# A change to a kernel

A Trainium2 kernel in raw Bass. Each change is traced through the code before it is run; then its result is given, and at the end why.

## The inputs

From the reference program:

~~~python
D_MODEL = 1024
BATCH = 1
SEQ = 512
DEPTH = 1
DEC_BATCH = 1
DEC_SEQ = 64
PAST_LEN = 512
CHUNK = 64
SB_HEAD_DIM = 64
SB_HEADS = D_MODEL // 128
SB_WIDTH = SB_HEADS * SB_HEAD_DIM
SB_QBLOCK = 128
LRU_WIDTH = D_MODEL // 2
LRU_BLOCKS = 8
LRU_BLOCK_DIM = LRU_WIDTH // LRU_BLOCKS
LRU_C = 8.0
CONV_W = 4
SSM_INNER = D_MODEL // 2
SSM_HEAD_DIM = 64
SSM_HEADS = SSM_INNER // SSM_HEAD_DIM
SSM_GROUPS = 2
SSM_HPG = SSM_HEADS // SSM_GROUPS
SSM_STATE = 128
SSM_CONV_DIM = SSM_INNER + 2 * SSM_GROUPS * SSM_STATE
MIX_WIDTH = SB_WIDTH + LRU_WIDTH + SSM_INNER
N_BRANCH = 3
IN_SPLITS = (SB_WIDTH, 2 * SB_WIDTH, 3 * SB_WIDTH,
             3 * SB_WIDTH + LRU_WIDTH, 3 * SB_WIDTH + 2 * LRU_WIDTH,
             3 * SB_WIDTH + 2 * LRU_WIDTH + SSM_INNER,
             3 * SB_WIDTH + 2 * LRU_WIDTH + SSM_INNER + SSM_CONV_DIM)
IN_PROJ_WIDTH = IN_SPLITS[-1] + SSM_HEADS
N_EXPERT_GROUPS = 4
EXPERTS_PER_GROUP = 8
N_EXPERTS = N_EXPERT_GROUPS * EXPERTS_PER_GROUP
~~~

The reference program's inputs, by name, type and shape:

~~~text
x_prompt: float32 [1, 512, 1024]
x_sample: float32 [1, 64, 1024]
cache_sb_k: float32 [1, 1, 512, 8, 64]
cache_sb_v: float32 [1, 1, 512, 8, 64]
state_lru_conv: float32 [1, 1, 3, 512]
state_lru_h: float32 [1, 1, 512]
state_ssm_conv: float32 [1, 1, 3, 1024]
state_ssm_h: float32 [1, 1, 8, 64, 128]
g_mix: float32 [1, 1024]
w_in: float32 [1, 1024, 4104]
w_gate: float32 [1, 1024, 3072]
b_gate: float32 [1, 3072]
w_branch_out: float32 [1, 1536, 1024]
w_out: float32 [1, 1024, 1024]
lru_conv_w: float32 [1, 4, 512]
lru_conv_b: float32 [1, 512]
lru_w_a: float32 [1, 8, 64, 64]
lru_b_a: float32 [1, 512]
lru_w_x: float32 [1, 8, 64, 64]
lru_b_x: float32 [1, 512]
lru_lambda: float32 [1, 512]
ssm_conv_w: float32 [1, 4, 1024]
ssm_conv_b: float32 [1, 1024]
ssm_dt_bias: float32 [1, 8]
ssm_a_log: float32 [1, 8]
ssm_d: float32 [1, 8]
ssm_norm_g: float32 [1, 512]
g_ffn: float32 [1, 1024]
w_router_group: float32 [1, 1024, 4]
b_router_group: float32 [1, 4]
w_router_expert: float32 [1, 1024, 32]
b_router_expert: float32 [1, 32]
w_expert_gate: float32 [1, 32, 1024, 512]
w_expert_up: float32 [1, 32, 1024, 512]
w_expert_down: float32 [1, 32, 512, 1024]
g_final: float32 [1024]
~~~

## The kernel

This version passes the check below. Parts that the changes do not touch are left out, as marked.

~~~python
from contextlib import ExitStack
import concourse.bass as bass
from concourse import mybir
F32 = mybir.dt.float32
F32R = mybir.dt.float32r
I32 = mybir.dt.int32
U32 = mybir.dt.uint32
ALU = mybir.AluOpType
ACT = mybir.ActivationFunctionType
AXX = mybir.AxisListType.X
P = 128
D = 1024
SEQ = 512
DEC = 64
PAST = 512
T = SEQ + DEC
HALF = T // 2
KD = D // P
TT = [(t * P, P) for t in range(SEQ // P)] + [(SEQ, DEC)]
NT = len(TT)
HEADS = 8
HD = 64
PAIRS = HEADS // 2
KB = SEQ // P
W = 512
WT = W // P
# ... lines 27 to 33 left out
SAMP = SEQ + GAP
# ... lines 35 to 42 left out
NE = NG * EPG
# ... lines 44 to 50 left out
NPC = EPAIRS + OPAIRS
# ... lines 52 to 57 left out
    PAR[_name] = _n
    _n += _k
# ... lines 60 to 66 stand in the diff
TOK0 = 1024
UNITS = [("v",)] + [("in", 512 + P * i) for i in range(4)] + [("in", P * i) for i in range(4)]
# ... lines 69 to 78 left out
OUTU = len(UNITS)
# ... lines 80 to 86 stand in the diff
    ITEMS += [("q", _c, h, 5 + _c, 0) for h in range(2)]
ITEMS += [("dt", 0, h, None, 0) for h in range(2)]
MIX0 = len(ITEMS)
# ... lines 90 to 98 left out
for _b in range(3):
    for _c in range(KD):
        for _h in range(2):
            ITEMS += [("g", _c, _h, UIX[("gate", _b * D + _c * P)], 0, _b),
                      ("b", _c, _h, UIX[("branch", _b, _c // 2)], _c % 2, _b)]
OUT0 = len(ITEMS)
# ... lines 105 to 110 stand in the diff
FIRST_OF, LAST_OF = {}, {}
for _i, _it in enumerate(ITEMS):
    for _u in ((_it[3], _it[3] + 1) if _it[0] in "zo" else (_it[3],)):
        FIRST_OF.setdefault(_u, _i)
# ... lines 115 to 121 stand in the diff
_arrived = [1, 1, 1, 1]
# ... lines 123 to 129 left out
    elif _u in (26, 28, OUTU + 1, OUTU + 3):
# ... lines 131 to 143 left out
SPLITS = sorted(SPLIT_AT, key=lambda u: (SPLIT_AT[u], u))
SPLIT_NO = {u: NVP + n for n, u in enumerate(SPLITS)}
# ... lines 146 to 154 stand in the diff
def att_at(u):
    return (7 * u) // 4
JOBS = {}
def job(item, *what):
    JOBS.setdefault(item, []).append((what[0], what[1:]))
# ... lines 160 to 170 stand in the diff
    job(IDX[("q", 0, 0)] + 2 + _i, "keys_out", _i)
# ... lines 172 to 193 left out
for _t in range(NT):
# ... lines 195 to 208 left out
for _t, _s in enumerate((34, 40, 48, 56, 63)):
# ... lines 210 to 216 left out
for _t in range(NT - 1):
# ... lines 218 to 231 left out
_e = OUT0 + 4 * NT
# ... lines 233 to 238 left out
NMIX = 2 + NT
# ... lines 240 to 243 left out
def trunk_and_experts(nc, a, o):
    ctx = ExitStack()
    with ctx:
# ... lines 247 to 254 left out
        cut = [0]
# ... lines 256 to 259 left out
        def at(off, *dims):
            n = 1
            for d in dims:
                n *= d
            v = arena[:, off:off + n]
            if len(dims) == 2:
                v = v.rearrange("p (a b) -> p a b", a=dims[0])
            if len(dims) == 3:
                v = v.rearrange("p (a b c) -> p a b c", a=dims[0], b=dims[1])
            return v
        def region(name, off, n, dt=F32R):
            return nc.alloc_sbuf_tensor_at(name, [P, n], dt, offset=arena_at + 4 * off)[:, :]
        ident, u_incl, u_strict, neg_l, neg_ones, ones, att_mask, ssd_mask = (
# ... lines 273 to 277 left out
        small = take(SMALL)
        gains_mix = region("gains_mix", take(KD), KD, F32)
        w_dt_off = take(KD * 8)
        w_dt = at(w_dt_off, KD, 8)
        h_off = take(NT * D)
        h = at(h_off, NT, D)
        merged_off = take(KD * T)
# ... lines 285 to 292 left out
        rest_r = [ring_r[:, 2 * s] for s in range(NSLOT)]
        high_r = [ring_r[:, 2 * s + 1] for s in range(NSLOT)]
        v_raw = ring[:, 0:4096].rearrange("p (k n) -> p k n", k=KD)
        v_rest = ring_flat[:, 0:4096].rearrange("p (k n) -> p k n", k=KD)
        v_high = ring_flat[:, 4096:8192].rearrange("p (k n) -> p k n", k=KD)
        front = cut[0]
        early_off = front + 2 * KD * T + WT * T
# ... lines 300 to 305 left out
        def pair_r(s, part, k):
            v = ring_r if s < NSLOT else early_r
            s %= NSLOT
            return v[:, 2 * s + part:2 * s + part + 3:2, k, :]
        def two_tiles(name, off, dt):
            return [region(f"{name}{j}", off + 2 * T * j, 2 * T, dt).rearrange("p (k t) -> p k t", k=2)
                    for j in range(KD // 2)]
# ... lines 313 to 318 stand in the diff
        u_rest_r = region("u_rest_r", h_off, KD * T).rearrange("p (k t) -> p k t", k=KD)
        q2_off = take(2 * PAIRS * T)
        q2 = at(q2_off, PAIRS, T)
# ... lines 322 to 329 left out
        z2 = at(z2_off, NT, W)
# ... lines 331 to 343 left out
        q3_off = q2_off + PAIRS * T
        sum_high, sum_rest = (region(name, q3_off + 1024 * j, 1024).rearrange("p (e n) -> p e n", e=2)
                              for j, name in enumerate(("sum_high", "sum_rest")))
# ... lines 347 to 352 stand in the diff
        st_a = at(xconv_off + 2048, P)
# ... lines 354 to 356 left out
        dtT = at(z2_off + 1536, T)
        assert xc_off + NT * D <= z2_off + 512
        cut[0] = tmp
# ... lines 360 to 382 left out
        def mixed(name, off, dt):
            return region(name, off, WT * T, dt).rearrange("p (k t) -> p k t", k=WT)
# ... lines 385 to 390 stand in the diff
        w_d_last = at(wexp_off, 2 * (DE // P), D)
        cut[0] = front + 24576
# ... lines 393 to 428 left out
        cut[0] = merged_off
# ... lines 430 to 446 left out
        cs = [small]
        def tiny(*dims):
            n = 1
            for d in dims:
                n *= d
# ... lines 452 to 458 stand in the diff
        dt_sb = sp_x[:, 0:40].rearrange("p (t h) -> p t h", t=NT)
        a_exp = tiny(8)
        dA = tiny(NT, 8)
# ... lines 462 to 465 left out
        cd = tiny(8)
        ssy = tiny(2)
        rsy = tiny(2)
# ... lines 469 to 476 stand in the diff
        rev = tiny(NE)
        iota_f = tiny(NE)
        tok_id = tiny(NT).bitcast(I32)
# ... lines 480 to 489 left out
        pj = ps("pj", [P, 2, 512])
# ... lines 491 to 494 left out
        ms = ps("ms", [P, 512])
        def add_bank(k):
            return (pj, zb)[k % NBANK // 2][:, k % 2, :]
        def last_bank(k):
# ... lines 499 to 505 stand in the diff
            lru_mu lru_h ob_r hs_ps hs_r td_r dec_ps acs_r d_r ea_r em_r e_r m_r xdt_r xdd_r tz_r mix_ps
            hcd_r h_r y0_r y1_r y2_r yg_r ssy_r vy_r sy_r yn_r yt_ps oc_r so_ps so_r so_out v_out tl_out
# ... lines 508 to 510 left out
        S = {n: sem(n) for n in names}
# ... lines 512 to 515 left out
        unit_in = [sem(f"unit_in{s}") for s in range(NSLOT)]
        unit_in += [sem("out_in")] * NSLOT
        unit_in += unit_in[1:3]
        def drained(n):
            e, v = DRAINED[n]
            return S["pj_act"] if e == 0 else S["pj_dve"], v
        def wait_drained(eng, n):
            s, v = drained(n)
            eng.wait_ge(s, v)
# ... lines 525 to 535 left out
        def tw_cols(t):
            o0, n = TT[t]
            lo = o0 if t < NT - 1 else SAMP
# ... lines 539 to 541 left out
        def _(sp):
            def reload_x(t):
                o0, n = TT[t]
                src = a["x_prompt"][0, o0:o0 + n, :] if t < NT - 1 else a["x_sample"][0]
                sp.dma_start(h[0:n, t, :], src).then_inc(x_in[t], 16)
            for t, (o0, n) in enumerate(TT):
                src = a["x_prompt"][0, o0:o0 + n, :] if t < NT - 1 else a["x_sample"][0]
# ... lines 549 to 556 stand in the diff
                    continue
                if u == 3:
                    sp.wait_ge(unit_in[1], 16)
                    sp.wait_ge(unit_in[2], 16)
                    sp.dma_start(kp_raw, a["cache_sb_k"][0, 0].rearrange("(b p) h d -> p b (h d)", p=P)
                                 ).then_inc(S["kp_in"], 16)
                    sp.dma_start(vp_sb, a["cache_sb_v"][0, 0].rearrange("(b p) h d -> p b (h d)", p=P)
                                 ).then_inc(S["vp_in"], 16)
                if BEFORE[u] is not None:
                    sp.wait_ge(S["pj_full"], LAST_OF[BEFORE[u]] + 1)
                if u == OUT_EARLY:
                    sp.wait_ge(S["mix_rest"], 2 + NT)
                    sp.wait_ge(S["pj_full"], MIX1 + 8 * KD)
                    sp.wait_ge(S["so_out"], 32)
                    sp.wait_ge(S["tl_out"], 16 * 6)
                if u == OUTU + 2:
                    sp.wait_ge(S["pj_full"], IDX[("g", KD - 1, 1, 2)] + 1)
                    reload_x(0)
                if unit[0] == "branch":
                    src = a["w_branch_out"][0, unit[1] * W:(unit[1] + 1) * W, 256 * unit[2]:256 * unit[2] + 256]
                    dst = (raw4 if unit[1] else ring4)[SLOT[u]]
                else:
                    w = a[{"in": "w_in", "gate": "w_gate", "out": "w_out"}[unit[0]]]
                    src = w[0, :, unit[1]:unit[1] + P]
                    dst = raw[SLOT[u]]
# ... lines 582 to 584 left out
            def load(kind, i, first, second, turn=0):
                name, dst, used, before, arrived = {
# ... lines 587 to 593 left out
                for j, w in enumerate((first, second)):
                    half = dst[:, k * j:k * (j + 1), :].rearrange("p k f -> p (k f)").unsqueeze(1)
# ... lines 596 to 640 left out
            for t, (o0, n) in enumerate(TT):
                sp.wait_ge(S["fin_r"], t + 1)
                dst = o["y_p"][0, o0:o0 + n, :] if t < NT - 1 else o["y_s"][0]
# ... lines 644 to 651 left out
        def _(pe):
# ... lines 653 to 655 left out
            def params(_):
                pe.wait_ge(S["consts"], 7)
# ... lines 658 to 660 left out
                pe.transpose(oa[:, 0:NST], st_b[0:NST, :], ident[0:NST, 0:NST]).then_inc(S["pe_par"], 1)
            def x_turn(t):
                n = TT[t][1]
                z = zz[t % 2]
                if t == 0:
                    pe.wait_ge(S["consts"], 1)
                pe.wait_ge(S["xn_r"], t + 1)
                if t >= 2:
                    pe.wait_ge(S["ut_u"], t - 1)
                for k in range(KD):
                    m = pe.transpose(z[:, k // 4, (k % 4) * P:(k % 4) * P + n], x0[0:n, t, k * P:(k + 1) * P],
                                     ident[0:n, 0:n])
                m.then_inc(S["xt_ps"], 1)
            def product(out, left, right, k, last=KD):
# ... lines 675 to 680 stand in the diff
                if n >= 2:
# ... lines 682 to 690 stand in the diff
                bank = pj[:, n % 2, :]
                if kind == "b":
                    br = it[5]
                    if hh == 0 and c == 0:
                        pe.wait_ge(*[(S["o_out"], PAIRS + 1), (S["mix_rest"], 2), (S["mix_rest"], 2 + NT)][br])
                    m_cols = slice(ct * P, (ct + 1) * P)
                    for k in range(WT):
# ... lines 698 to 700 left out
                        else:
                            m = product(bank[:, 0:HALF], (ring_r4[:, 2 * s + 1, k, m_cols], ring_r4[:, 2 * s, k, m_cols]),
                                        (out_high[br][:, k, cols], out_rest[br][:, k, cols]), k, WT)
                elif kind == "o":
                    o0, rows_n = TT[c]
# ... lines 706 to 736 stand in the diff
                                    (u_high_r[:, k, cols], u_rest_r[:, k, cols]), k)
                m.then_inc(S["pj_full"], 1)
            def past_keys(i):
                if i == 0:
                    pe.wait_ge(S["kp_in"], 16)
                    pe.wait_ge(S["ut_r"], NT)
# ... lines 743 to 746 left out
            def keys_out(t):
                o0, n = TT[t]
                z = [oa, ms][t % 2]
                if t == 0:
                    pe.wait_ge(S["par_up"], 3)
                    wait_drained(pe, IDX[("k", WT - 1, 1)])
# ... lines 753 to 757 left out
            def dt_turn(_):
# ... lines 759 to 765 stand in the diff
                z = zz[u % 2]
                if u == 0:
                    wait_drained(pe, IDX[("q", WT - 1, 1)])
                    wait_drained(pe, IDX[("k", WT - 1, 1)])
# ... lines 770 to 815 left out
            def att_values(u):
# ... lines 817 to 823 stand in the diff
                if kind == "p":
# ... lines 825 to 850 left out
            def ssm_turn(t):
                lo, n = tw_cols(t)
# ... lines 853 to 873 left out
            def ssd_decay(c):
# ... lines 875 to 888 left out
                lo, _ = tw_cols(c)
# ... lines 890 to 893 left out
            def ssd_mix(c):
                o0, n = TT[c]
                lo, _ = tw_cols(c)
# ... lines 897 to 1068 left out
            def ranks(t):
                pe.wait_ge(S["route_in"], t + 1 if t < NT - 1 else NT + 1)
                cols = slice(t * NE, (t + 1) * NE)
# ... lines 1072 to 1076 left out
            def table(lo, hi):
# ... lines 1078 to 1081 left out
                if hi == NT:
                    m.then_inc(S["route_ps"], 1)
            def weights(_):
                pe.wait_ge(S["route_in"], NT + 3)
# ... lines 1086 to 1088 left out
                m.then_inc(S["route_ps"], 1)
            def over_tables():
                pe.wait_ge(S["route_in"], NT + 4)
# ... lines 1092 to 1094 left out
                                      stop=c == 2 * NT - 1)
                m.then_inc(S["route_ps"], 1)
# ... lines 1097 to 1105 stand in the diff
                    if name in steps:
# ... lines 1107 to 1109 left out
            pe.wait_ge(S["routed"], 2)
# ... lines 1111 to 1114 left out
            pe.wait_ge(S["routed"], 3)
# ... lines 1116 to 1136 left out
        def _(act):
            act.dma_start(st_a[0:KD, :], a["g_mix"][0].rearrange("(r p) -> r p", p=P)).then_inc(S["gmix_in"], 16)
            def x_norm(t):
# ... lines 1140 to 1145 left out
            def gain_up():
                act.wait_ge(S["pe_par"], 1)
                act.activation(gains_mix, ms[:, 0:KD], ACT.Copy).then_inc(S["par_up"], 1)
            def u_split(t):
                o0, n = TT[t]
# ... lines 1151 to 1159 stand in the diff
                act.activation(high_r[s], raw[s], ACT.Copy).then_inc(S["high_r"], 1)
            def merged_split(c, hh):
                v = slice(hh * HALF, (hh + 1) * HALF)
                act.wait_ge(S["gm_r"], 2 * KD + 2 * c + hh + 1)
                act.activation(merged_high[c // 2][:, c % 2, v], merged[c // 2][:, c % 2, v], ACT.Copy
                               ).then_inc(S["mix_high"], 1)
            def mix_split(br, i):
                k, cols = mix_part(br, i)
                act.wait_ge(*((S["ob_r"], WT) if br == 1 else (S["oc_r"], i + 1)))
                if br == 2 and i == 0:
                    act.wait_ge(S["pj_full"], MIX1 + 4 * KD)
                act.activation(out_high[br][:, k, cols], out_mix[br][:, k, cols], ACT.Copy).then_inc(S["mix_high"], 1)
            def params(_):
# ... lines 1173 to 1186 stand in the diff
                bank = pj[:, n % 2, :]
                lo = hh * HALF
                if kind == "q":
# ... lines 1190 to 1196 stand in the diff
                        act.wait_ge(ko_out[0], 16 * 3)
                        act.wait_ge(ko_out[1], 16 * 2)
                        act.wait_ge(S["dt_ps"], 1)
                    m = act.activation(z2[0:r, t, 256 * c:256 * (c + 1)], bank[0:r, 0:256], ACT.Copy, scale=0.5)
# ... lines 1201 to 1207 stand in the diff
                    if j < 2 and hh == 0:
# ... lines 1209 to 1222 left out
                elif kind == "g":
# ... lines 1224 to 1229 left out
                        wait_drained(act, n - 3)
# ... lines 1231 to 1242 stand in the diff
                if t == 0:
# ... lines 1244 to 1246 left out
                act.activation(ko[t % 2][0:n, :], [oa, ms][t % 2][0:n, :], ACT.Copy).then_inc(S["ko_r"], 1)
                act.wait_ge(S["ko_r"], t + 1)
                dst = o["k_p"][0, 0, o0:o0 + n] if t < NT - 1 else o["k_s"][0, 0]
                act.dma_start(dst.rearrange("s h d -> s (h d)"), ko[t % 2][0:n, :]).then_inc(ko_out[t % 2], 16)
# ... lines 1251 to 1294 left out
            def both(z):
# ... lines 1296 to 1394 left out
            def expert_pair(i, spare, ahead=True, before=True, over=None):
# ... lines 1396 to 1399 left out
                for q, done in enumerate(("down_a", "down_b")):
# ... lines 1401 to 1403 left out
                    half = slice(q * 512, (q + 1) * 512)
# ... lines 1405 to 1430 left out
            steps = {f.__name__: f for f in (keys_out, att_scores, att_after, att_values, silu, state_in,
                                             ssm_turn, lru, lru_scan, ssd_decay, ssd_exp, ssd_norm, tails_turn,
                                             state_out, ffn_norm, ffn_turn, split, mix_split, merged_split, params,
# ... lines 1434 to 1449 stand in the diff
                        steps[name](*args)
# ... lines 1451 to 1456 left out
            act.wait_ge(S["routed"], 3)
# ... lines 1458 to 1477 left out
        def _(dve):
            links = [0]
            def link(ins):
                links[0] += 1
                ins.then_inc(S["dve_c"], 1)
                dve.wait_ge(S["dve_c"], links[0])
            def x_norm(t):
# ... lines 1485 to 1492 left out
            def x_turn(t):
                o0, n = TT[t]
                z = zz[t % 2]
                dve.wait_ge(S["xt_ps"], t + 1)
                if t == 0:
                    dve.wait_ge(S["par_up"], 1)
                for b in range(2):
                    m = dve.tensor_tensor(u_rest[:, 4 * b:4 * b + 4, o0:o0 + n],
                                          z[:, b, :].rearrange("p (k l) -> p k l", k=4)[:, :, 0:n],
                                          bc(gains_mix[:, 4 * b:4 * b + 4].unsqueeze(2), P, 4, n), ALU.mult)
                m.then_inc(S["ut_u"], 1)
            def u_split(t):
                o0, n = TT[t]
                dve.wait_ge(S["ut_h"], t + 1)
                v = slice(o0, o0 + n)
# ... lines 1508 to 1516 stand in the diff
                dve.wait_ge(S["high_r"], SPLIT_NO[u] + 1)
                dve.tensor_tensor(rest_r[s], raw[s], high_r[s], ALU.subtract).then_inc(S["rest_r"], 1)
            def merged_split(c, hh):
                v = slice(hh * HALF, (hh + 1) * HALF)
                dve.wait_ge(S["mix_high"], NMIX + 2 * c + hh + 1)
                dve.tensor_tensor(merged_rest[c // 2][:, c % 2, v], merged[c // 2][:, c % 2, v],
                                  merged_high[c // 2][:, c % 2, v], ALU.subtract).then_inc(S["mix_rest"], 1)
            def mix_split(br, i):
                k, cols = mix_part(br, i)
                dve.wait_ge(S["mix_high"], (i if br == 1 else i + 2) + 1)
                dve.tensor_tensor(out_rest[br][:, k, cols], out_mix[br][:, k, cols], out_high[br][:, k, cols],
                                  ALU.subtract).then_inc(S["mix_rest"], 1)
# ... lines 1529 to 1535 stand in the diff
                for name, k in (("b_gate", 24), ("ssm_conv_w", 40), ("lru_b_a", 8)):
# ... lines 1537 to 1539 left out
                dve.tensor_scalar(sp_x[:, 40:44], lam, -1.0, None, ALU.mult)
# ... lines 1541 to 1551 stand in the diff
                    br = it[5]
                    k = (n - MIX1) // 2
                    wait_drained(dve, n - 1)
                    dst = merged[c // 2][:, c % 2, lo:lo + HALF] if br == 0 else gtmp[k % 2]
                    if k == 0:
                        dve.wait_ge(S["v_out"], 32)
# ... lines 1558 to 1563 left out
                elif kind == "o":
# ... lines 1565 to 1567 left out
                        dve.wait_ge(x_in[t], 32)
# ... lines 1569 to 1574 stand in the diff
                dve.tensor_copy(kpT[:, i, :], zz[i // 2][:, i % 2, :]).then_inc(S["kp_r"], 1)
            def dt_raw():
                dve.wait_ge(S["dt_ps"], 1)
# ... lines 1578 to 1636 left out
            def conv(j):
                src = xp[j % 2]
# ... lines 1639 to 1649 left out
                dst = (xconv if ssm else xc)[:, c, :]
# ... lines 1651 to 1875 left out
                dve.tensor_copy(slot_weight[:, 0:EPAIRS], zb[:, 1, 0:EPAIRS]).then_inc(S["routed"], 1)
# ... lines 1877 to 1890 left out
                dve.tensor_copy(over_total, over_incl[:, NE - 1:NE]).then_inc(S["routed"], 1)
# ... lines 1892 to 1927 left out
                dve.tensor_copy(slot_weight[:, cols], zb[:, 1, 0:OPAIRS]).then_inc(S["routed"], 1)
# ... lines 1929 to 1964 left out
            def expert_pair(i, spare, ahead=True, behind=2, over=None, last=False):
# ... lines 1966 to 1977 left out
                if over is None:
                    dve.tensor_scalar(slot_hot, tok_no, slot_tok[:, bass.ds(i, 1)], None, ALU.is_equal)
                    dve.tensor_copy(weight_now, slot_weight[:, bass.ds(i, 1)]).then_inc(S["hot_r"], 1)
                    for q in range(2):
                        half = slice(q * 512, (q + 1) * 512)
# ... lines 1983 to 1988 left out
                else:
                    dve.tensor_scalar(over_hot, tok_no, slot_tok[:, i:i + 1], None, ALU.is_equal)
                    dve.tensor_copy(weight_now, slot_weight[:, i:i + 1]).then_inc(S["hot_r"], 1)
                    for q in range(2):
                        half = slice(q * 512, (q + 1) * 512)
                        dve.wait_ge(S["yh_r"], 2 * i + q + 1)
                        dve.scalar_tensor_tensor(out=over_rest[:, half], in0=zb[:, q, :],
                                                 scalar=weight_now, in1=over_high[:, half],
                                                 op0=ALU.mult, op1=ALU.subtract).then_inc(S["yl_r"], 1)
# ... lines 1998 to 2010 left out
            steps = {f.__name__: f for f in (past_keys, att_scores, att_soft, conv, silu, ssm_turn, lru,
                                             lru_scan, ssd_decay, ssd_exp, ssd_mix, ssd_norm, ssd_turn, ffn_norm,
                                             split, mix_split, merged_split, params, x_turn, u_split, x_norm,
                                             pick_group, pick_first, pick_second, place_tile, hots, slots, weights)}
# ... lines 2015 to 2026 stand in the diff
                        steps[name](*args)
# ... lines 2028 to 2034 left out
            dve.wait_ge(S["routed"], 3)
# ... lines 2036 to 2057 left out
        def _(pool):
# ... lines 2059 to 2065 left out
            lo = 0
            for name, k in PAR_ROWS:
# ... lines 2068 to 2070 left out
                src = a[name][0]
                if len(src.shape) == 1:
                    src = src.rearrange("(r p) -> r p", p=P)
                elif len(src.shape) == 2:
                    src = src.rearrange("k (r p) -> (k r) p", p=P)
                pool.dma_start(st_a[lo:lo + k, :], src).then_inc(S["par_in"], 16)
# ... lines 2077 to 2090 left out
            pool.memset(xp[1], 0.0).then_inc(S["consts"], 1)
            pool.wait_ge(S["consts"], 7)
# ... lines 2093 to 2103 stand in the diff
            for lo, n, name in ((0, 8, "ssm_dt_bias"), (8, 8, "ssm_a_log"), (16, 8, "ssm_d"),
# ... lines 2105 to 2110 stand in the diff
                pool.tensor_copy(sum_high[:, :, 0:n], src[:, :, 0:n]).then_inc(S["pool_c"], 1)
                cnt[0] += 1
# ... lines 2113 to 2115 left out
            def att_after(u):
# ... lines 2117 to 2121 left out
                if kind == "p":
                    n = SEQ - kb * P
                    if kb == 0:
                        pool.memset(s[:, :, 0:PAIRS * DEC], 0.0).then_inc(S["s_sum"], 2)
# ... lines 2126 to 2142 left out
            def lru_weights():
# ... lines 2144 to 2151 left out
                for g, name in enumerate(("lru_w_a", "lru_w_x")):
                    blocks = a[name][0].rearrange("(c q) i j -> q i c j", q=2)
                    for q in range(2):
                        half = slice(q * HD, (q + 1) * HD)
# ... lines 2156 to 2221 left out
            def item(n):
                it = ITEMS[n]
                if it[0] == "b" and it[5] > 0:
                    _, c, hh = it[:3]
                    k = (n - MIX1) // 2
                    wait_drained(pool, n)
                    v = merged[c // 2][:, c % 2, hh * HALF:(hh + 1) * HALF]
                    pool.tensor_tensor(v, v, gtmp[k % 2], ALU.add).then_inc(S["gm_r"], 1)
# ... lines 2230 to 2235 stand in the diff
            steps = {f.__name__: f for f in (att_after, lru, ssd_decay, ssd_exp, ssd_mix, ffn_norm)}
# ... lines 2237 to 2250 left out
            pool.wait_ge(S["pj_full"], NITEM)
# ... lines 2252 to 2303 left out
~~~

## The check

Each version is built for the chip and then run in the instruction-level simulator with its race detector on. The run must end, and the outputs must be finite and agree with the reference within bounds. A version can fail by a data race, a semaphore race, a deadlock, NaN or inf, wrong values, a read of memory that it has not written, or a refusal by the build. The simulator fills memory that was never written with NaN and refuses most reads of bytes that still belong to an earlier tile.

## Change 1, to the kernel above

~~~diff
--- before.py
+++ after.py
@@ -60,7 +60,7 @@
 NPAR = _n
 NST = 36
 TAILS = 80
-SMALL = 1312
+SMALL = 1040
 ARENA = 53200
 ROUND = 12582912.0
 DT_RAW, DT_EXP, DT_LOG, DT_END = 2, 3, 4, 6
@@ -80,7 +80,7 @@
 UNITS += [("out", P * i) for i in range(4, 8)]
 UIX = {u: i for i, u in enumerate(UNITS)}
 NSLOT = 4
-ITEMS = [("v", 0, t, 0, 0) for t in range(NT)]
+ITEMS = [("v", c, t, 0, 0) for ts in ((0, 1), (2,), (3,), (4,)) for c in range(2) for t in ts]
 for _c in range(WT):
     ITEMS += [("k", _c, h, 1 + _c, 0) for h in range(2)]
 for _c in range(WT):
@@ -105,6 +105,8 @@
 for _t in range(NT):
     ITEMS += [("o", _t, q, UIX[("out", 256 * q)], 0) for q in range(4)]
 DVE_KINDS = ("k", "b", "o")
+def packed(it):
+    return it[0] in ("v", "z", "o") and (it[1] if it[0] == "o" else it[2]) == NT - 1
 IDX = {}
 for _i, _it in enumerate(ITEMS):
     IDX[(_it[0],) + _it[1:3] + _it[5:]] = _i
@@ -115,7 +117,6 @@
         LAST_OF[_u] = _i
 OUT_EARLY = UIX[("out", 0)]
 NVP = 4
-NVD = 2
 FIRST_SLOT = 2 * NSLOT
 SLOT, BEFORE, ARRIVAL = {0: 0, 1: FIRST_SLOT, 2: FIRST_SLOT + 1}, {0: None, 1: None, 2: None}, {0: 1, 1: 1, 2: 1}
 _in_slot = [0] * NSLOT
@@ -146,9 +147,10 @@
 DRAINED = []
 _cnt = [0, 0]
 for _it in ITEMS:
-    _e = 1 if _it[0] in DVE_KINDS else 0
+    _e = 1 if _it[0] in DVE_KINDS or packed(_it) else 0
     _cnt[_e] += 1
     DRAINED.append((_e, _cnt[_e]))
+PACKED = {i: n + 1 for n, i in enumerate(i for i, it in enumerate(ITEMS) if packed(it))}
 ATT = [("p", hp, kb) for hp in range(PAIRS) for kb in reversed(range(KB))]
 ATT += [("d", 0, kb) for kb in reversed(range(PAST // P + 1))]
 NATT = len(ATT)
@@ -160,11 +162,11 @@
 for _u in SPLITS:
     job(SPLIT_AT[_u], "split", _u)
 for _t in range(2, NT):
-    job(_t - 1, "x_turn", _t)
-    job(_t - 1, "u_split", _t)
+    job(2 * _t - 1, "x_turn", _t)
+    job(2 * _t - 1, "u_split", _t)
     if _t + 1 < NT:
-        job(_t - 1, "x_norm", _t + 1)
-job(NT, "params", 0)
+        job(2 * _t - 1, "x_norm", _t + 1)
+job(2 * NT, "params", 0)
 for _i in range(4):
     job(IDX[("k", 0, 0)] + 3 + _i, "past_keys", _i)
 for _i in range(NT):
@@ -313,6 +315,9 @@
         merged = two_tiles("merged", merged_off, F32)
         merged_rest = two_tiles("merged_rest", merged_off, F32R)
         merged_high = two_tiles("merged_high", early_off + NSLOT * 2048, F32R)
+        merged_rest_all, merged_high_all = (region(name, off, KD * T).rearrange("p (k t) -> p k t", k=KD) for name, off
+                                            in (("merged_rest_all", merged_off),
+                                                ("merged_high_all", early_off + NSLOT * 2048)))
         uh_off = take(KD * T)
         u_high_r = region("u_high_r", uh_off, KD * T).rearrange("p (k t) -> p k t", k=KD)
         u_rest = region("u_rest", h_off, KD * T, F32).rearrange("p (k t) -> p k t", k=KD)
@@ -347,6 +352,8 @@
         neg_ones_r = region("neg_ones_r", q3_off + 2048, P)
         xp_off = [take(584) for _ in range(2)]
         xp = [at(x, 584) for x in xp_off]
+        u_pack = region("u_pack", cut[0], KD * P).rearrange("p (k n) -> p k n", k=KD)
+        assert cut[0] + KD * P <= ARENA
         v_sb = at(merged_off, NT, W)
         vp_sb = at(merged_off + NT * W, KB, W)
         kp_raw = at(xconv_off, KB, W)
@@ -385,6 +392,8 @@
         out_mix = [None, mixed("lru_out", q2_off + PAIRS * T, F32), mixed("ssm_out", xconv_off, F32)]
         out_rest = [None, mixed("lru_rest", q2_off + PAIRS * T, F32R), mixed("ssm_rest", xconv_off, F32R)]
         out_high = [None, mixed("lru_high", gb_off, F32R), mixed("ssm_high", q2_off, F32R)]
+        merged_pack = region("merged_pack", front + 8192, KD * P).rearrange("p (k n) -> p k n", k=KD)
+        out_part = at(front + 8192 + KD * P, 256)
         wexp_off = front
         w_u = at(wexp_off + 8192, 2 * KD, DE)
         w_d = at(wexp_off + 16384, 2 * (DE // P), D)
@@ -452,7 +461,9 @@
             cs[0] += n
             assert cs[0] <= small + SMALL
             return at(cs[0] - n, *dims)
-        w_dt_h = tiny(KD * 8)
+        w_dt_pack_off = cs[0]
+        tiny(KD * 16)
+        dt_sel = tiny(8)
         ssq = tiny(8)
         rstd = tiny(8)
         sp_x, sp_e, sp_u, sp_l, sp_m, sp_p = (tiny(44) for _ in range(6))
@@ -469,8 +480,7 @@
         ss2 = tiny(8)
         rs2 = tiny(8)
         w_r = tiny(KD, 36)
-        w_dt_hr = region("w_dt_high_r", small, KD * 8).rearrange("p (k n) -> p k n", k=KD)
-        w_dt_rr = region("w_dt_rest_r", w_dt_off, KD * 8).rearrange("p (k n) -> p k n", k=KD)
+        w_dt_pack = region("w_dt_pack", w_dt_pack_off, KD * 16).rearrange("p (k n) -> p k n", k=KD)
         w_sel = tiny(NT, 2)
         ss3 = tiny(2, NT)
         rs3 = tiny(8)
@@ -499,7 +509,7 @@
             return (pj, za, zb)[k % NT // 2][:, k % NT % 2, :]
         u2d = nc.dram_tensor("u2d", (T, D), F32, kind="Internal").ap()
         names = """
-            route_ps route_in routed mix_high mix_rest vp_in consts gmix_in ut_u ut_h high_r rest_r v_rest_p wdt_r
+            route_ps route_in routed mix_high mix_rest vp_in consts gmix_in ut_u ut_h pack_r high_sum_r high_r rest_r wdt_r
             gb_zero par_in bc_in kp_in par_up ssq_r var_r std_r xn_r pe_par xt_ps ut_r pj_full pj_act pj_dve
             kp_ps kp_r ko_ps ko_r dt_ps dt_raw dt_r z_r nab_r ln_e l_r sp_r zw_r s_sum w_r_ o_r o_out
             masked conv_c silu_t silu_r turn_ps turn_r lruw_in lruw_z lru_ps lru_tr lru_ac lru_gt lru_m2
@@ -549,8 +559,8 @@
                 sp.dma_start(x0[0:n, t, :], src).then_inc(x_in[t], 16)
                 if t == 1:
                     for c in range(2):
-                        sp.dma_start(v_raw[:, 4 * c:4 * c + 4, :],
-                                     a["w_in"][0, 512 * c:512 * (c + 1), 1024:1536].rearrange("(k p) n -> p k n", p=P)
+                        sp.dma_start(v_raw[:, :, 256 * c:256 * (c + 1)],
+                                     a["w_in"][0, :, 1024 + 256 * c:1280 + 256 * c].rearrange("(k p) n -> p k n", p=P)
                                      ).then_inc(unit_in[3 * c], 16)
             for u, unit in enumerate(UNITS):
                 if u == 0:
@@ -675,6 +685,9 @@
                 pe.matmul(out, left[0], right[0], start=k == 0, stop=False)
                 pe.matmul(out, left[0], right[1], start=False, stop=False)
                 return pe.matmul(out, left[1], right[0], start=False, stop=k == last - 1)
+            def two_passes(out, both, right, k):
+                pe.matmul(out, both, right[0], start=k == 0, stop=False)
+                return pe.matmul(out, both, right[1], start=False, stop=k == KD - 1)
             def item(n):
                 it = ITEMS[n]
                 kind, c, hh, u, ct = it[:5]
@@ -682,9 +695,11 @@
                     wait_drained(pe, n - 2)
                 if kind == "v":
                     pe.wait_ge(S["ut_r"], hh + 1)
+                if packed(it):
+                    pe.wait_ge(S["pack_r"], 4 if kind == "o" else 2)
                 s = SLOT.get(u)
                 if u in SPLIT_NO:
-                    pe.wait_ge(S["rest_r"], SPLIT_NO[u + 1 if kind in "zo" else u] + 1 - NVD)
+                    pe.wait_ge(S["rest_r"], SPLIT_NO[u + 1 if kind in "zo" else u] + 1)
                 elif u is not None and kind != "v":
                     pe.wait_ge(unit_in[s], 16 * ARRIVAL[u])
                 cols = slice(hh * HALF, (hh + 1) * HALF)
@@ -706,31 +721,42 @@
                     if n == OUT0 + 1:
                         pe.wait_ge(S["mix_rest"], NMIX + 2 * KD)
                     out = bank[0:rows_n, 0:256].rearrange("p (a b) -> p a b", a=2)
-                    for k in range(KD):
+                    if packed(it):
+                        out = bank[:, 0:256].rearrange("p (a b) -> p a b", a=2)
+                        for k in range(KD):
+                            m = two_passes(out, merged_pack[:, k, :], (pair_r(s, 1, k), pair_r(s, 0, k)), k)
+                    for k in range(0 if packed(it) else KD):
                         if n == OUT0:
                             pe.wait_ge(S["mix_rest"], NMIX + 2 * k + 1)
                         mh, mr = (x[k // 2][:, k % 2, o0:o0 + rows_n] for x in (merged_high, merged_rest))
                         m = product(out, (mh, mr), (pair_r(s, 1, k), pair_r(s, 0, k)), k)
                 elif kind == "v":
                     o0, rows_n = TT[hh]
+                    half = slice(256 * c, 256 * (c + 1))
                     for k in range(KD):
-                        if hh == 0 and k % 2 == 0:
-                            j = k // 2
-                            pe.wait_ge(*((S["rest_r"], j + 1) if j < NVD else (S["v_rest_p"], j - NVD + 1)))
+                        if hh == 0 and k % 4 == 0:
+                            pe.wait_ge(S["rest_r"], 2 * c + k // 4 + 1)
                         uh, ur = (x[:, k, o0:o0 + rows_n] for x in (u_high_r, u_rest_r))
-                        m = product(bank[0:rows_n, :], (uh, ur), (v_high[:, k, :], v_rest[:, k, :]), k)
+                        if packed(it):
+                            m = two_passes(bank[:, 0:256], u_pack[:, k, :], (v_high[:, k, half], v_rest[:, k, half]), k)
+                            continue
+                        m = product(bank[0:rows_n, 0:256], (uh, ur), (v_high[:, k, half], v_rest[:, k, half]), k)
                 elif kind == "z":
                     o0, rows_n = TT[hh]
                     out = bank[0:rows_n, 0:256].rearrange("p (a b) -> p a b", a=2)
-                    for k in range(KD):
+                    if packed(it):
+                        out = bank[:, 0:256].rearrange("p (a b) -> p a b", a=2)
+                        for k in range(KD):
+                            m = two_passes(out, u_pack[:, k, :], (pair_r(s, 1, k), pair_r(s, 0, k)), k)
+                    for k in range(0 if packed(it) else KD):
                         uh, ur = (x[:, k, o0:o0 + rows_n] for x in (u_high_r, u_rest_r))
                         m = product(out, (uh, ur), (pair_r(s, 1, k), pair_r(s, 0, k)), k)
                 elif kind == "dt":
                     if hh == 0:
                         pe.wait_ge(S["wdt_r"], 2)
                     for k in range(KD):
-                        m = product(bank[0:8, 0:HALF], (w_dt_hr[:, k, :], w_dt_rr[:, k, :]),
-                                    (u_high_r[:, k, cols], u_rest_r[:, k, cols]), k)
+                        m = two_passes(bank[0:16, 0:HALF], w_dt_pack[:, k, :],
+                                       (u_high_r[:, k, cols], u_rest_r[:, k, cols]), k)
                 else:
                     for k in range(KD):
                         m = product(bank[:, 0:HALF], (high_r[s][:, k, :], rest_r[s][:, k, :]),
@@ -759,7 +785,7 @@
                 wait_drained(pe, IDX[("dt", 0, 1)])
                 pe.wait_ge(S["ko_r"], NT)
                 for t, (o0, n) in enumerate(TT):
-                    m = pe.transpose(ms[0:n, t * 8:t * 8 + 8], dtT[0:8, o0:o0 + n], ident[0:8, 0:8])
+                    m = pe.matmul(ms[0:n, t * 8:t * 8 + 8], dtT[0:16, o0:o0 + n], dt_sel[0:16, :], start=True, stop=True)
                 m.then_inc(S["dt_ps"], 1)
             def att_scores(u):
                 kind, hp, kb = ATT[u]
@@ -817,7 +843,8 @@
                 kind, hp, kb = ATT[u]
                 w = att_a[u % 2]
                 if u == 0:
-                    wait_drained(pe, IDX[("v", 0, NT - 1)])
+                    wait_drained(pe, IDX[("v", 1, NT - 1)])
+                    wait_drained(pe, IDX[("v", 1, NT - 2)])
                     pe.wait_ge(S["vp_in"], 16)
                     pe.wait_ge(S["ko_r"], NT)
                 pe.wait_ge(S["w_r_"], u + 1)
@@ -1097,9 +1124,8 @@
             steps = {f.__name__: f for f in (past_keys, keys_out, dt_turn, att_scores, att_after, att_values,
                                              state_in, ssm_turn, lru, ssd_decay, ssd_mix, ssd_turn, tails_turn,
                                              state_out, ffn_turn, logits, ranks, table, weights, params, x_turn)}
-            pe.wait_ge(S["consts"], 1)
+            x_turn(0)
             gain_turn()
-            x_turn(0)
             x_turn(1)
             for n in range(NITEM + 1):
                 for name, args in JOBS.get(n, []):
@@ -1151,9 +1177,9 @@
                 act.wait_ge(S["ut_u"], t + 1)
                 act.activation(u_high_r[:, :, o0:o0 + n], u_rest[:, :, o0:o0 + n], ACT.Copy).then_inc(S["ut_h"], 1)
             def v_split(j):
-                ks = slice(2 * j, 2 * j + 2)
+                ks, half = slice(4 * (j % 2), 4 * (j % 2) + 4), slice(256 * (j // 2), 256 * (j // 2) + 256)
                 act.wait_ge(unit_in[3 * (j // 2)], 16)
-                act.activation(v_high[:, ks, :], v_raw[:, ks, :], ACT.Copy).then_inc(S["high_r"], 1)
+                act.activation(v_high[:, ks, half], v_raw[:, ks, half], ACT.Copy).then_inc(S["high_r"], 1)
             def split(u):
                 s = SLOT[u]
                 act.wait_ge(unit_in[s], 16 * ARRIVAL[u])
@@ -1173,14 +1199,39 @@
                 act.wait_ge(S["par_in"], 16 * (len(PAR_ROWS) + 2))
                 act.wait_ge(S["consts"], 7)
                 act.activation(neg_ones_r, neg_ones, ACT.Copy)
-                act.activation(w_dt_hr, w_dt, ACT.Copy).then_inc(S["wdt_r"], 1)
+                act.activation(w_dt_pack[:, :, 0:8], w_dt, ACT.Copy).then_inc(S["wdt_r"], 1)
                 act.wait_ge(S["pe_par"], 2)
                 act.wait_ge(S["ut_u"], NT)
                 act.activation(cpar, ms[:, 0:NPAR], ACT.Copy).then_inc(S["par_up"], 1)
                 act.activation(cst, oa[:, 0:NST], ACT.Copy).then_inc(S["par_up"], 1)
+            def store_values(n):
+                for i in range(n + 1):
+                    if i > n - 2:
+                        wait_drained(act, i)
+                wait_drained(act, IDX[("v", 1, NT - 2)])
+                act.dma_start(o["v_p"][0, 0].rearrange("(t p) h d -> p t (h d)", p=P),
+                              v_sb[:, 0:NT - 1, :]).then_inc(S["v_out"], 16)
+                act.dma_start(o["v_s"][0, 0].rearrange("s h d -> s (h d)"),
+                              v_sb[0:DEC, NT - 1, :]).then_inc(S["v_out"], 16)
             def item(n):
                 it = ITEMS[n]
                 kind, c, hh = it[:3]
+                if packed(it):
+                    act.wait_ge(S["pj_full"], n + 1)
+                    if kind == "v":
+                        dst, half = v_sb[0:DEC, hh, 256 * c:256 * (c + 1)], 1.0
+                    elif kind == "z":
+                        if c == 0:
+                            act.wait_ge(S["dt_ps"], 1)
+                        dst, half = z2[0:DEC, hh, 256 * c:256 * (c + 1)], 0.5
+                    else:
+                        dst, half = out_part[0:DEC, :], 0.5
+                        if hh > 0:
+                            wait_drained(act, n - 1)
+                    act.activation(dst, pj[DEC:P, n % 2, 0:256], ACT.Copy, scale=half).then_inc(S["high_sum_r"], 1)
+                    if n == IDX[("v", 1, NT - 1)]:
+                        store_values(n)
+                    return
                 if kind in DVE_KINDS:
                     return
                 act.wait_ge(S["pj_full"], n + 1)
@@ -1190,7 +1241,7 @@
                     m = act.activation(q2[:, c, lo:lo + HALF], bank[:, 0:HALF], ACT.Copy, scale=HD ** -0.5)
                 elif kind == "v":
                     r = TT[hh][1]
-                    m = act.activation(v_sb[0:r, hh, :], bank[0:r, :], ACT.Copy)
+                    m = act.activation(v_sb[0:r, hh, 256 * c:256 * (c + 1)], bank[0:r, 0:256], ACT.Copy)
                 elif kind == "z":
                     t, r = hh, TT[hh][1]
                     if n == IDX[("z", 0, 0)]:
@@ -1201,7 +1252,7 @@
                 elif kind == "dt":
                     if hh == 0:
                         act.wait_ge(S["xt_ps"], NT)
-                    m = act.activation(dtT[0:8, lo:lo + HALF], bank[0:8, 0:HALF], ACT.Copy)
+                    m = act.activation(dtT[0:16, lo:lo + HALF], bank[0:16, 0:HALF], ACT.Copy)
                 elif kind in ("x", "r"):
                     j = c + (XT if kind == "r" else 0)
                     dst = xp[j % 2]
@@ -1231,12 +1282,6 @@
                     j = PAR["b_gate"] + br * KD + c
                     m = act.activation(gsb[k % 2], bank[:, 0:HALF], ACT.Tanh, scale=0.5, bias=cpar[:, j:j + 1])
                 m.then_inc(S["pj_act"], 1)
-                if n == IDX[("v", 0, NT - 1)]:
-                    act.wait_ge(*drained(n))
-                    act.dma_start(o["v_p"][0, 0].rearrange("(t p) h d -> p t (h d)", p=P),
-                                  v_sb[:, 0:NT - 1, :]).then_inc(S["v_out"], 16)
-                    act.dma_start(o["v_s"][0, 0].rearrange("s h d -> s (h d)"),
-                                  v_sb[0:DEC, NT - 1, :]).then_inc(S["v_out"], 16)
             def keys_out(t):
                 o0, n = TT[t]
                 act.wait_ge(S["ko_ps"], t + 1)
@@ -1434,16 +1479,16 @@
                                              x_norm, u_split)}
             act.wait_ge(S["pool_c"], 1)
             act.activation(rstd[:, NT:NT + 1], att_s[:, 0, 0:1], ACT.Sqrt)
-            gain_up()
             x_norm(0)
             x_norm(1)
+            gain_up()
+            u_split(0)
             v_split(0)
-            u_split(0)
             v_split(1)
+            u_split(1)
             v_split(2)
             v_split(3)
             x_norm(2)
-            u_split(1)
             for n in range(NITEM + 1):
                 for name, args in JOBS.get(n, []):
                     if name in steps:
@@ -1508,9 +1553,9 @@
                 dve.tensor_tensor(u_rest_r[:, :, v], u_rest[:, :, v], u_high_r[:, :, v], ALU.subtract
                                   ).then_inc(S["ut_r"], 1)
             def v_split(j):
-                ks = slice(2 * j, 2 * j + 2)
+                ks, half = slice(4 * (j % 2), 4 * (j % 2) + 4), slice(256 * (j // 2), 256 * (j // 2) + 256)
                 dve.wait_ge(S["high_r"], j + 1)
-                dve.tensor_tensor(v_rest[:, ks, :], v_raw[:, ks, :], v_high[:, ks, :], ALU.subtract
+                dve.tensor_tensor(v_rest[:, ks, half], v_raw[:, ks, half], v_high[:, ks, half], ALU.subtract
                                   ).then_inc(S["rest_r"], 1)
             def split(u):
                 s = SLOT[u]
@@ -1529,7 +1574,8 @@
             def params(_):
                 par_half()
                 dve.wait_ge(S["wdt_r"], 1)
-                dve.tensor_tensor(w_dt_rr, w_dt, w_dt_hr, ALU.subtract
+                dve.tensor_tensor(dt_sel, ident[:, 0:8], ident[:, 8:16], ALU.add)
+                dve.tensor_tensor(w_dt_pack[:, :, 8:16], w_dt, w_dt_pack[:, :, 0:8], ALU.subtract
                                   ).then_inc(S["wdt_r"], 1)
             def par_half():
                 dve.wait_ge(S["par_up"], 3)
@@ -1541,11 +1587,16 @@
             def item(n):
                 it = ITEMS[n]
                 kind, c, hh = it[:3]
-                if kind not in DVE_KINDS:
+                if kind not in DVE_KINDS and not packed(it):
                     return
                 dve.wait_ge(S["pj_full"], n + 1)
                 bank = pj[:, n % 2, :]
                 lo = hh * HALF
+                if kind in "vz":
+                    dve.wait_ge(S["high_sum_r"], PACKED[n])
+                    dst = (v_sb if kind == "v" else z2)[0:DEC, hh, 256 * c:256 * (c + 1)]
+                    m = dve.scalar_tensor_tensor(out=dst, in0=bank[0:DEC, 0:256], scalar=1.0 if kind == "v" else 0.5,
+                                                 in1=dst, op0=ALU.mult, op1=ALU.add)
                 if kind == "k":
                     m = dve.tensor_copy(kT[:, c, lo:lo + HALF], bank[:, 0:HALF])
                 elif kind == "b":
@@ -1569,6 +1620,10 @@
                     v = h[0:r, t, 256 * q:256 * (q + 1)]
                     m = dve.scalar_tensor_tensor(out=v, in0=bank[0:r, 0:256], scalar=0.5, in1=v,
                                                  op0=ALU.mult, op1=ALU.add)
+                    if packed(it):
+                        link(m)
+                        dve.wait_ge(S["high_sum_r"], PACKED[n])
+                        m = dve.tensor_tensor(v, v, out_part[0:r, :], ALU.add)
                 m.then_inc(S["pj_dve"], 1)
             def past_keys(i):
                 dve.wait_ge(S["kp_ps"], i + 1)
@@ -2015,12 +2070,14 @@
             x_norm(0)
             x_norm(1)
             x_turn(0)
+            u_split(0)
             v_split(0)
-            u_split(0)
+            x_turn(1)
             v_split(1)
-            x_turn(1)
+            u_split(1)
+            v_split(2)
+            v_split(3)
             x_norm(2)
-            u_split(1)
             for n in range(NITEM + 1):
                 for name, args in JOBS.get(n, []):
                     if name in steps:
@@ -2093,11 +2150,6 @@
             pool.sem_inc(S["masked"], 1)
             pool.iota(iota_i, [[1, NE]], base=0, channel_multiplier=0)
             pool.iota(tok_id, [[P, NT]], base=0, channel_multiplier=1).then_inc(S["ids_r"], 1)
-            for j in range(NVD, NVP):
-                ks = slice(2 * j, 2 * j + 2)
-                pool.wait_ge(S["high_r"], j + 1)
-                pool.tensor_tensor(v_rest[:, ks, :], v_raw[:, ks, :], v_high[:, ks, :], ALU.subtract
-                                   ).then_inc(S["v_rest_p"], 1)
             pool.wait_ge(unit_in[3], 16)
             pool.dma_start(w_dt, a["w_in"][0, :, 4096:4104].rearrange("(k p) n -> p k n", p=P)
                            ).then_inc(S["par_in"], 16)
@@ -2105,6 +2157,9 @@
                                 (24, 4, "b_router_group"), (28, 32, "b_router_expert")):
                 pool.dma_start(rowc[:, lo:lo + n], a[name][0:1, :].partition_broadcast(P)
                               ).then_inc(S["bc_in"], 16)
+            pool.wait_ge(S["ut_r"], NT)
+            for j, src in enumerate((u_high_r, u_rest_r)):
+                pool.tensor_copy(u_pack[:, :, j * DEC:(j + 1) * DEC], src[:, :, SEQ:T]).then_inc(S["pack_r"], 1)
             pool.wait_ge(S["xt_ps"], NT)
             pool.memset(gb[:, :, SEQ:TW], 0.0).then_inc(S["gb_zero"], 1)
             def parts(src, n, last):
@@ -2230,6 +2285,10 @@
             def ffn_norm(t):
                 n = TT[t][1]
                 if t == 0:
+                    pool.wait_ge(S["mix_rest"], NMIX + 2 * KD)
+                    for j, src in enumerate((merged_high_all, merged_rest_all)):
+                        pool.tensor_copy(merged_pack[:, :, j * DEC:(j + 1) * DEC], src[:, :, SEQ:T]
+                                         ).then_inc(S["pack_r"], 1)
                     pool.wait_ge(S["gm_r"], 4 * KD)
                     pool.wait_ge(S["so_out"], 32)
                     pool.dma_start(g_ffn, a["g_ffn"][0:1, :].partition_broadcast(P)).then_inc(S["gains_in"], 16)
~~~

### Trace

1. The hunks in order.
- `SMALL` 1312→1040.
- V items become (column half c, token tile t), 10 instead of 5.
- `packed`, `PACKED`, `DRAINED` change; `NVD` goes.
- x_turn/u_split/x_norm jobs move to items 2t-1, params to 10.
- New views: `merged_*_all`, `u_pack`, `merged_pack`, `out_part`, `dt_sel`, `w_dt_pack`.
- Semaphores: `pack_r` and `high_sum_r` in, `v_rest_p` out.
- SP loads V by column halves.
- PE: `two_passes`, packed v/z/o items, dt with M=16, `dt_turn` as a matmul, prologue order.
- ACT: v_split slices, 16-row dt, `store_values`, packed items.
- DVE: v_split(0..3), `dt_sel`, packed sums.
- Pool: copies into `u_pack` and `merged_pack`.

2. V order: items 0..9 = (0,0),(0,1),(1,0),(1,1),(0,2),(1,2),(0,3),(1,3),(0,4),(1,4) as (c,t). x_turn(2) is at job 3 and tile 2 is first used at item 4; job 5 serves item 6; job 7 serves item 8. x_norm(3) is at job 3, x_turn(3) at job 5; x_norm(4) at 5, x_turn(4) at 7. No tile is asked for before its job.

3. Prologue cycle? PE: x_turn(0) waits `consts` 1 (inside it) and `xn_r` 1, then gain_turn. ACT: x_norm(0), x_norm(1), gain_up (`pe_par` 1), u_split(0), v_split(0), v_split(1), u_split(1). DVE: x_norm(0), x_norm(1), x_turn(0) (`xt_ps` 1, `par_up` 1), u_split(0), v_split(0), x_turn(1), v_split(1), u_split(1). ACT's u_split(1) needs `ut_u` 2 from DVE's x_turn(1), which in DVE's stream comes right after v_split(0) with `high_r` 1, already given. Every edge points backwards.

4. V weights. `unit_in[0]` covers columns 0:256 and `unit_in[3]` 256:512; v_split(j) waits `unit_in[3 * (j // 2)]` and takes half j//2, k group j%2. PE at t=0 waits `rest_r` 2c+k//4+1: 1,2 for c=0 and 3,4 for c=1. DVE now makes all four, so `rest_r` for units is `SPLIT_NO`+1 = 4+n+1, which equals `high_r`'s numbering. The in-place v_rest write follows ACT's read of the same slice through `high_r` j+1. The removed Pool waits served only the removed subtraction.

5. Do the drain counts agree? Packed items are counted on `pj_dve` only; ACT returns before its `pj_act` increment, and DVE passes its filter for them. Items 8 and 9 give `pj_dve` 1 and 2; `high_sum_r` 1 and 2 are given in item order, which `PACKED` numbers. PE's `wait_drained(pe, n - 2)` reaches DVE's read, which itself follows ACT's read through `high_sum_r`. The two engines never read the bank at once.

6. Arithmetic of packed items: lhsT is 64 columns of high and 64 of rest, so PSUM rows 0:64 hold u_high·(Wh+Wr) and 64:128 hold u_rest·(Wh+Wr). ACT moves rows `DEC:P` to partitions 0:64, both starts on quadrant edges; DVE adds rows 0:64 with the same factor (1.0 or 0.5). DVE has one PSUM input. The sum has one more small term than `product`. Values hold.

7. `store_values(9)`: waits drained 8 and 9 (`pj_dve` 2), then drained(7) (`pj_act` 8), and only then starts both DMAs. DVE's part depends on `high_sum_r`, incremented earlier in ACT's stream. `att_values` has both waits as well.

8. `u_pack` written before read? Pool waits `ut_r` 5, from u_split(4) at job 7, and copies both halves; PE item 8 waits `pack_r` 2. Pool has issued the w_dt and row DMAs before, so it holds nobody. The x reload over `h_off` waits on later PE items, which follow `pack_r`. Whether a buffer carved after `cut[0] = tmp` reaches `u_pack` is in left-out lines; the printed assert bounds only the arena end.

9. dt: `w_dt_pack[:, :, 0:8]` by ACT (`wdt_r` 1), 8:16 by DVE (`wdt_r` 2), `dt_sel` by DVE just before; PE waits `wdt_r` 2. The skipped increment on `dt_sel` is covered since VectorE is a strict FIFO with a pipeline flush between ops, and the printed x_turn likewise increments on its second op. `ident[:,0:8] + ident[:,8:16]` has ones at (r, r mod 8) for r<16, so the matmul adds high and rest rows and transposes. dtT rows 0:16 are all written. The five `start=True` matmuls into `ms` clear bits, not data, as the Trainium skill's PSUM page states, and none accumulates.

10. z2 and dtT overlap (1536..2112). ACT waits `dt_ps` at the first z and again for packed z with c==0, so the overwrite comes after PE's read.

11. `merged_pack` at front+8192..9216. If nothing unseen is taken in between, uh is front..4608, q2 4608..9216, so it covers the tail of `lru_rest`. Pool waits `mix_rest` NMIX+2KD; that follows every branch-2 sum, hence PE's branch-1 reads. PE's packed o waits `pack_r` 4. `merged_*_all` have the same k*T layout as the pair tiles. Pool's ffn_norm(0) needs only merged results here, so no cycle with the o items shows.

12. `out_part` at front+9216..9472, reused by q=0..3: ACT with `hh > 0` waits drained(n-1), DVE adds after `link(m)` and `PACKED[n]`. WAR and RAW close. Its region lies also in `w_u` (wexp_off+8192). A weight DMA gated only by `pj_full` NITEM would race with ACT's write and DVE's read of the last item, since both come after that increment. The gate is in left-out SP lines, so this stays an open risk and no finding.

13. Space: `SMALL` shrinks by 272 while the tinies grow by 72; the total cannot be formed, and `assert cs[0] <= small + SMALL` would refuse. Split placement (`SPLIT_AT`) is also left out; if it follows `FIRST_OF`, the +5 shift carries through.

14. Weighing: no printed line fails. The riskiest new access is `out_part`; inside the o items it is closed by `wait_drained(act, n - 1)` and `dve.wait_ge(S["high_sum_r"], PACKED[n])`, with the later `w_u` load as the remainder. Next is `u_pack`'s placement. The forecast is a pass; were it to fail, a data race on one of those two buffers would be likeliest.

Verdict before the run: it passes the check (chance of passing: 72 in 100).

### Result

The version read memory that it had not written, or went out of bounds.

~~~text
RuntimeError: Attempt to read data for sbuf tensor merged_high_all_67 (id: 25) accessed memory that's potentially conflicting with
  - merged_high0_62 (line 273, 
~~~

## Trying a fix

The refused read is through `merged_high_all`; `merged_high0` is the tensor whose bytes it meets. Line 273, the last number before the message is cut, belongs to `merged_high0` and counts to the `return` of `region`, which allocates each view as its own tensor. ACT's `merged_split` writes `merged_high0` to `merged_high3`, two k slices each. Pool then waits for `mix_rest` at `NMIX + 2 * KD` and reads the same bytes through the newly added whole view, so the order is right but the owner is wrong. The added `merged_rest_all` repeats the slip over `merged_rest`. Pool has to read through the writing tensors: four copies per half, each counted, so `pack_r` ends at 2 + 8 = 10. The `u_pack` copies already read the tensors that `u_split` writes.

~~~diff
--- before.py
+++ after.py
@@ -316,7 +316,4 @@
         merged_rest = two_tiles("merged_rest", merged_off, F32R)
         merged_high = two_tiles("merged_high", early_off + NSLOT * 2048, F32R)
-        merged_rest_all, merged_high_all = (region(name, off, KD * T).rearrange("p (k t) -> p k t", k=KD) for name, off
-                                            in (("merged_rest_all", merged_off),
-                                                ("merged_high_all", early_off + NSLOT * 2048)))
         uh_off = take(KD * T)
         u_high_r = region("u_high_r", uh_off, KD * T).rearrange("p (k t) -> p k t", k=KD)
@@ -697,5 +694,5 @@
                     pe.wait_ge(S["ut_r"], hh + 1)
                 if packed(it):
-                    pe.wait_ge(S["pack_r"], 4 if kind == "o" else 2)
+                    pe.wait_ge(S["pack_r"], 2 + KD if kind == "o" else 2)
                 s = SLOT.get(u)
                 if u in SPLIT_NO:
@@ -2287,7 +2284,8 @@
                 if t == 0:
                     pool.wait_ge(S["mix_rest"], NMIX + 2 * KD)
-                    for j, src in enumerate((merged_high_all, merged_rest_all)):
-                        pool.tensor_copy(merged_pack[:, :, j * DEC:(j + 1) * DEC], src[:, :, SEQ:T]
-                                         ).then_inc(S["pack_r"], 1)
+                    for j, src in enumerate((merged_high, merged_rest)):
+                        for i in range(KD // 2):
+                            pool.tensor_copy(merged_pack[:, 2 * i:2 * i + 2, j * DEC:(j + 1) * DEC],
+                                             src[i][:, :, SEQ:T]).then_inc(S["pack_r"], 1)
                     pool.wait_ge(S["gm_r"], 4 * KD)
                     pool.wait_ge(S["so_out"], 32)
~~~

Each copy now reads one tensor that its producer wrote, and the eight copies fill all eight k slices of both halves of `merged_pack`. The v and z items still wait for 2; the o items wait for 2 + 8 = 10, which Pool reaches without waiting on them. No space is added. The remaining risk is a second fault that the early stop hid, mainly `out_part` inside `w_u`, whose load is gated in left-out lines. Chance of passing: 70 in 100.

The patched version failed with a data race.

~~~text
RaceCondition: Single-core race (core 0)
WRITE(arena) without proper synchronization with prior op READ(arena) which is DVE instruction #623, but this WRITE is only synchronized with DVE instructions through #610. The current op is SDMA packets on HWDGE queue of SP (qSPDynamicHW) engines 0,1,2,3,4,5,6,7,8,9,10,11,12,13,14,15 (#88 on engine 0).
Prior Instruction I-10009 : DVE TensorTensor wait:S[high_sum_r]>=7 out=[dt.float32@arena_set+7032:[[53200, 64], [1, 256]]] in=[dt.float32@arena_set+7032:[[53200, 64], [1, 256]], dt.float32@arena_set+29560:[[53200, 64], [1, 256]]] op=AluOpType.add  update:S[pj_dve]++1
[cut]
~~~

### A second try, on top of the first

The run shows the first fault gone: the packed o items now execute, and a second fault, which step 12 had left open, appears. The prior read is the DVE `tensor_tensor` waiting for `high_sum_r` 7, the o item with q = 2, on the h slice at 7032 and `out_part` at 29560. As `out_part` is `front` + 9216, `front` is 20344 and `w_u` starts at 28536, so `out_part` lies 1024 words inside it. The writer on SP is likely the first `w_u` load. It is ordered after DVE #610 only: `pj_full` carries PE's reads and what PE has waited for, not this addition. The repair needs space that no weight load overwrites. The six `sp_` tinies in `small`, 6 * 44 = 264 words, are used for dt and the LRU parameters before the out items, so they can hold the 256.

~~~diff
--- before.py
+++ after.py
@@ -391,5 +391,4 @@
         out_high = [None, mixed("lru_high", gb_off, F32R), mixed("ssm_high", q2_off, F32R)]
         merged_pack = region("merged_pack", front + 8192, KD * P).rearrange("p (k n) -> p k n", k=KD)
-        out_part = at(front + 8192 + KD * P, 256)
         wexp_off = front
         w_u = at(wexp_off + 8192, 2 * KD, DE)
@@ -464,4 +463,5 @@
         ssq = tiny(8)
         rstd = tiny(8)
+        out_part = at(cs[0], 256)
         sp_x, sp_e, sp_u, sp_l, sp_m, sp_p = (tiny(44) for _ in range(6))
         dt_sb = sp_x[:, 0:40].rearrange("p (t h) -> p t h", t=NT)
~~~

The expert loads no longer touch `out_part`, and no space is added. ACT's first write follows `pj_full` of an o item, hence the mixing sums that come after the SSM and LRU work on the tinies; `wait_drained(act, n - 1)` orders its reuse. Two risks remain in left-out lines: a late reader of a `sp_` tiny, and a `w_u` load gated before PE's last read of `merged_pack`, which stays where it was. Chance of passing: 73 in 100.

The patched version passed the check.

The run confirms that `out_part` was the contested buffer: only its place changed, and the race is gone; no chip run was made. That is a cure without added order or a lost part of the change. That "The six `sp_` tinies" are free by the out items was guessed from left-out lines; the run shows no clash. The view removal and the wait for 10 were not run apart. The first patch moves the same bytes under the names that wrote them, so it answers the checker and removes no fault that the code shows for a chip; the second removes a real race.

## Why change 1 failed

No instruction writes under the name `merged_high_all`, although every byte behind it is written. The rule, that bytes are read under the allocation that wrote them, comes from the message and from the stated check on bytes of an earlier tile. Before the change these lines were safe because PE read the same tiles that `merged_split` wrote.

The bytes would have been the same either way: tile j starts at 2*T*j and holds two rows of T, so row k lies at k*T in both forms. By the code only the checker objects to this read; no run on a chip is shown.

The second fault has another rule: a count given by PE covers what PE itself has done and waited for, and not what ACT and DVE still do after PE's item. The old o items kept no partial result under `w_u`. `out_part` is written by ACT and read by DVE after `pj_full` has counted the item, so a load released by PE's progress can overwrite it. That would be a real hazard on a chip too.

The trace in hindsight. Step 11 went wrong: "`merged_*_all` have the same k*T layout as the pair tiles". The layout is right, but it was taken as enough, and nobody asked who writes the bytes under the new name. `two_tiles("merged_high", ...)` beside `region(name, off, KD * T)` shows two allocations on one range.

Step 12 saw the second fault and named both the buffer and the load, but kept it as "an open risk and no finding", and step 14 still forecast a pass. Its words "no printed line fails" were false, since Pool's copy from `merged_high_all` is printed, and the kind of failure it named as likeliest, a data race, was not the first one. It also expected the race at the last item; the run reported the item before it, q = 2. The question to press was which wait of SP ahead of that load follows DVE's addition. Those waits are in left-out lines, and the message shows that they reach DVE only through #610.

Step 9 leaned on the pipeline flush to cover `dt_sel`. The Trainium skill's VectorE page says the flush is no data-visibility fence, so that reason was weak, though the patched version keeps the line and passes. Step 5 was also wrong for the packed `o` items: there DVE reads `bank[0:r, 0:256]` before its wait on `high_sum_r`, so DVE and ACT may read one bank at once. They read partitions 0:64 and 64:128, which are different quadrants, and only the `pj_dve` increment follows ACT's read; the patched version keeps this order. The growth of 72 in step 13 recounts correctly.

To carry over. When a change reads live bytes through another allocation, check that the bytes read were written under that name; equal addresses and a correct semaphore wait do not satisfy this simulator. When it puts a scratch buffer inside the range of a later load, check that the load is ordered after every engine's last use of the buffer, directly or through a count whose giver has itself waited for that use.
